# GQA rotary embedding: the half-swap moves from a TensorE permutation matmul to SBUF-to-SBUF DMAs

A Trainium2 kernel in raw Bass, reviewed for correctness before it was run.

## The reference

~~~python
import math
import jax, jax.numpy as jnp
from jax import lax
import numpy as np
D_MODEL = 1024
BATCH = 1
SEQ = 512
DEPTH = 2
GRID_W = 64
Q_BLOCK = 128
NORM_EPS = 1e-6
ROPE_THETA = 10000.0
HY_D = 256
HY_ORDER = 2
HY_EMB = 33
HY_BANDS = (HY_EMB - 1) // 2
HY_FILTER_HIDDEN = 64
HY_DECAY_TARGET = 1e-2
HY_FAST_DECAY_PCT = 0.3
HY_SLOW_DECAY_PCT = 1.5
GQA_HEADS = 8
GQA_KV_HEADS = 2
GQA_HEAD_DIM = 64
MLA_HEADS = 4
MLA_Q_RANK = 256
MLA_KV_RANK = 128
MLA_NOPE_DIM = 64
MLA_ROPE_DIM = 32
MLA_V_DIM = 64
D_MIX = HY_D + GQA_HEADS * GQA_HEAD_DIM + MLA_HEADS * MLA_V_DIM
D_FF = 2816
IN_SPLITS = ((HY_ORDER + 1) * HY_D, GQA_HEADS * GQA_HEAD_DIM, GQA_KV_HEADS * GQA_HEAD_DIM,
             GQA_KV_HEADS * GQA_HEAD_DIM, MLA_Q_RANK, MLA_KV_RANK, MLA_ROPE_DIM)
D_IN = 1952
kernel_name = 'hybrid_hyena_gqa_mla_encoder'
F32 = jnp.float32
def rms_norm(x, g):
    xf = x.astype(F32)
    y = xf * lax.rsqrt(jnp.mean(xf * xf, axis=-1, keepdims=True) + NORM_EPS)
    return (y * g.astype(F32)).astype(x.dtype)
def dwconv3(x, w, b):
    xp = jnp.pad(x, ((0, 0), (1, 1), (0, 0)))
    return xp[:, :-2] * w[0] + xp[:, 1:-1] * w[1] + xp[:, 2:] * w[2] + b
def axial_rope_tables(row_idx, col_idx, rot_dim):
    n_axis = rot_dim // 4
    inv = ROPE_THETA ** (-jnp.arange(n_axis, dtype=F32) / n_axis)
    ang = jnp.concatenate([row_idx[:, None].astype(F32) * inv,
                           col_idx[:, None].astype(F32) * inv], axis=-1)
    return jnp.cos(ang), jnp.sin(ang)
def apply_rope(x, cos, sin):
    x1, x2 = jnp.split(x.astype(F32), 2, axis=-1)
    return jnp.concatenate([x1 * cos - x2 * sin, x1 * sin + x2 * cos], axis=-1).astype(x.dtype)
def hyena_position_features(L):
    t = jnp.linspace(0.0, 1.0, L, dtype=F32)[:, None]
    w = 2.0 * math.pi * jnp.arange(L, dtype=F32)[:, None] / L
    f = jnp.linspace(1e-4, HY_BANDS - 1, HY_BANDS, dtype=F32)[None, :]
    z = jnp.concatenate([t, jnp.cos(f * w), -jnp.sin(f * w)], axis=-1)
    max_decay = math.log(HY_DECAY_TARGET) / HY_FAST_DECAY_PCT
    min_decay = math.log(HY_DECAY_TARGET) / HY_SLOW_DECAY_PCT
    deltas = jnp.linspace(min_decay, max_decay, HY_D, dtype=F32)
    window = jnp.exp(-t * jnp.abs(deltas)[None, :])
    return z, window
def hyena_filters(z, window, w1, b1, f1, w2, b2, f2, w3):
    h = jnp.sin(f1.astype(F32) * (z @ w1.astype(F32) + b1.astype(F32)))
    h = jnp.sin(f2.astype(F32) * (h @ w2.astype(F32) + b2.astype(F32)))
    h = (h @ w3.astype(F32)).reshape(-1, HY_ORDER, 2, HY_D)
    return h * window[:, None, None, :]
def bidir_fftconv(u, h_fwd, h_bwd, skip):
    L = u.shape[1]
    k = jnp.concatenate([h_fwd, h_bwd[::-1]], axis=0)
    uf = jnp.fft.rfft(u.astype(F32), n=2 * L, axis=1)
    kf = jnp.fft.rfft(k, axis=0)
    y = jnp.fft.irfft(uf * kf[None], n=2 * L, axis=1)[:, :L]
    return (y + u.astype(F32) * skip.astype(F32)).astype(u.dtype)
def hyena_mixer(u, conv_w, conv_b, filters, skip):
    uc = dwconv3(u, conv_w, conv_b)
    v, x1, x2 = jnp.split(uc, 3, axis=-1)
    z = v
    for i, gate in enumerate((x1, x2)):
        z = gate * bidir_fftconv(z, filters[:, i, 0], filters[:, i, 1], skip[i])
    return z
def gqa_attention(q, k, v, scale):
    B, L, Hq, d = q.shape
    Hkv = k.shape[2]
    G = Hq // Hkv
    nb = L // Q_BLOCK
    qb = q.reshape(B, nb, Q_BLOCK, Hkv, G, d).transpose(1, 0, 3, 4, 2, 5)
    def one_block(qi):
        s = jnp.einsum('bkgqd,bskd->bkgqs', qi, k, preferred_element_type=F32) * scale
        p = jax.nn.softmax(s, axis=-1).astype(v.dtype)
        return jnp.einsum('bkgqs,bskd->bkgqd', p, v)
    o = lax.map(one_block, qb)
    return o.transpose(1, 0, 4, 2, 3, 5).reshape(B, L, Hq * d)
def mla_attention(q_nope, q_pe, k_nope, k_pe, v, scale):
    B, L, H, dn = q_nope.shape
    dr = q_pe.shape[-1]
    dv = v.shape[-1]
    nb = L // Q_BLOCK
    qn = q_nope.reshape(B, nb, Q_BLOCK, H, dn).transpose(1, 0, 3, 2, 4)
    qr = q_pe.reshape(B, nb, Q_BLOCK, H, dr).transpose(1, 0, 3, 2, 4)
    def one_block(args):
        qn_i, qr_i = args
        s = (jnp.einsum('bhqd,bshd->bhqs', qn_i, k_nope, preferred_element_type=F32)
             + jnp.einsum('bhqr,bsr->bhqs', qr_i, k_pe, preferred_element_type=F32)) * scale
        p = jax.nn.softmax(s, axis=-1).astype(v.dtype)
        return jnp.einsum('bhqs,bshd->bhqd', p, v)
    o = lax.map(one_block, (qn, qr))
    return o.transpose(1, 0, 3, 2, 4).reshape(B, L, H * dv)
def setup_inputs(seed: int = 0) -> dict:
    key = jax.random.key(seed)
    ks = jax.random.split(key, 30)
    def nrm(k, shape, scale):
        return jax.random.normal(k, shape, F32) * scale
    def gain(k, n):
        return 1.0 + 0.05 * jax.random.normal(k, (DEPTH, n), F32)
    hy_cols = (HY_ORDER + 1) * HY_D
    return {
        'x': nrm(ks[0], (BATCH, SEQ, D_MODEL), 1.0),
        'mix_pre_norm': gain(ks[1], D_MODEL),
        'w_in': nrm(ks[2], (DEPTH, D_MODEL, D_IN), D_MODEL ** -0.5),
        'hy_conv_w': nrm(ks[3], (DEPTH, 3, hy_cols), 3 ** -0.5),
        'hy_conv_b': nrm(ks[4], (DEPTH, hy_cols), 0.01),
        'hy_filt_w1': nrm(ks[5], (DEPTH, HY_EMB, HY_FILTER_HIDDEN), HY_EMB ** -0.5),
        'hy_filt_b1': nrm(ks[6], (DEPTH, HY_FILTER_HIDDEN), 0.1),
        'hy_filt_freq1': gain(ks[7], HY_FILTER_HIDDEN),
        'hy_filt_w2': nrm(ks[8], (DEPTH, HY_FILTER_HIDDEN, HY_FILTER_HIDDEN), HY_FILTER_HIDDEN ** -0.5),
        'hy_filt_b2': nrm(ks[9], (DEPTH, HY_FILTER_HIDDEN), 0.1),
        'hy_filt_freq2': gain(ks[10], HY_FILTER_HIDDEN),
        'hy_filt_w3': nrm(ks[11], (DEPTH, HY_FILTER_HIDDEN, HY_ORDER * 2 * HY_D), HY_FILTER_HIDDEN ** -0.5),
        'hy_skip': nrm(ks[12], (DEPTH, HY_ORDER, HY_D), 0.5),
        'gqa_q_norm': gain(ks[13], GQA_HEAD_DIM),
        'gqa_k_norm': gain(ks[14], GQA_HEAD_DIM),
        'mla_q_a_norm': gain(ks[15], MLA_Q_RANK),
        'mla_w_uq': nrm(ks[16], (DEPTH, MLA_Q_RANK, MLA_HEADS * (MLA_NOPE_DIM + MLA_ROPE_DIM)), MLA_Q_RANK ** -0.5),
        'mla_kv_a_norm': gain(ks[17], MLA_KV_RANK),
        'mla_w_ukv': nrm(ks[18], (DEPTH, MLA_KV_RANK, MLA_HEADS * (MLA_NOPE_DIM + MLA_V_DIM)), MLA_KV_RANK ** -0.5),
        'hy_out_norm': gain(ks[19], HY_D),
        'gqa_out_norm': gain(ks[20], GQA_HEADS * GQA_HEAD_DIM),
        'mla_out_norm': gain(ks[21], MLA_HEADS * MLA_V_DIM),
        'w_out': nrm(ks[22], (DEPTH, D_MIX, D_MODEL), D_MIX ** -0.5),
        'mix_post_norm': gain(ks[23], D_MODEL),
        'ffn_pre_norm': gain(ks[24], D_MODEL),
        'w_up': nrm(ks[25], (DEPTH, D_MODEL, 2 * D_FF), D_MODEL ** -0.5),
        'ffn_conv_w': nrm(ks[26], (DEPTH, 3, 2 * D_FF), 3 ** -0.5),
        'ffn_conv_b': nrm(ks[27], (DEPTH, 2 * D_FF), 0.01),
        'w_down': nrm(ks[28], (DEPTH, D_FF, D_MODEL), D_FF ** -0.5),
        'ffn_post_norm': gain(ks[29], D_MODEL),
    }
def reference(x, mix_pre_norm, w_in, hy_conv_w, hy_conv_b, hy_filt_w1, hy_filt_b1, hy_filt_freq1,
              hy_filt_w2, hy_filt_b2, hy_filt_freq2, hy_filt_w3, hy_skip, gqa_q_norm, gqa_k_norm,
              mla_q_a_norm, mla_w_uq, mla_kv_a_norm, mla_w_ukv, hy_out_norm, gqa_out_norm,
              mla_out_norm, w_out, mix_post_norm, ffn_pre_norm, w_up, ffn_conv_w, ffn_conv_b,
              w_down, ffn_post_norm):
    B, L, _ = x.shape
    rows = L // GRID_W
    row_idx = jnp.broadcast_to(jnp.arange(rows)[:, None], (rows, GRID_W)).reshape(L)
    col_idx = jnp.broadcast_to(jnp.arange(GRID_W)[None, :], (rows, GRID_W)).reshape(L)
    cos_g, sin_g = axial_rope_tables(row_idx, col_idx, GQA_HEAD_DIM)
    cos_m, sin_m = axial_rope_tables(row_idx, col_idx, MLA_ROPE_DIM)
    z_pos, window = hyena_position_features(L)
    offsets = [int(o) for o in np.cumsum(IN_SPLITS)[:-1]]
    for l in range(DEPTH):
        h = rms_norm(x, mix_pre_norm[l])
        proj = h @ w_in[l]
        hy_in, gq, gk, gv, mq, mkv, mkr = jnp.split(proj, offsets, axis=-1)
        filters = hyena_filters(z_pos, window, hy_filt_w1[l], hy_filt_b1[l], hy_filt_freq1[l],
                                hy_filt_w2[l], hy_filt_b2[l], hy_filt_freq2[l], hy_filt_w3[l])
        y_hy = hyena_mixer(hy_in, hy_conv_w[l], hy_conv_b[l], filters, hy_skip[l])
        q = rms_norm(gq.reshape(B, L, GQA_HEADS, GQA_HEAD_DIM), gqa_q_norm[l])
        k = rms_norm(gk.reshape(B, L, GQA_KV_HEADS, GQA_HEAD_DIM), gqa_k_norm[l])
        q = apply_rope(q, cos_g[:, None, :], sin_g[:, None, :])
        k = apply_rope(k, cos_g[:, None, :], sin_g[:, None, :])
        v = gv.reshape(B, L, GQA_KV_HEADS, GQA_HEAD_DIM)
        y_gqa = gqa_attention(q, k, v, GQA_HEAD_DIM ** -0.5)
        cq = rms_norm(mq, mla_q_a_norm[l])
        qm = (cq @ mla_w_uq[l]).reshape(B, L, MLA_HEADS, MLA_NOPE_DIM + MLA_ROPE_DIM)
        q_nope, q_pe = jnp.split(qm, [MLA_NOPE_DIM], axis=-1)
        q_pe = apply_rope(q_pe, cos_m[:, None, :], sin_m[:, None, :])
        ckv = rms_norm(mkv, mla_kv_a_norm[l])
        kv = (ckv @ mla_w_ukv[l]).reshape(B, L, MLA_HEADS, MLA_NOPE_DIM + MLA_V_DIM)
        k_nope, v_m = jnp.split(kv, [MLA_NOPE_DIM], axis=-1)
        k_pe = apply_rope(mkr, cos_m, sin_m)
        y_mla = mla_attention(q_nope, q_pe, k_nope, k_pe, v_m,
                              (MLA_NOPE_DIM + MLA_ROPE_DIM) ** -0.5)
        groups = jnp.concatenate([rms_norm(y_hy, hy_out_norm[l]),
                                  rms_norm(y_gqa, gqa_out_norm[l]),
                                  rms_norm(y_mla, mla_out_norm[l])], axis=-1)
        x = x + rms_norm(groups @ w_out[l], mix_post_norm[l])
        h = rms_norm(x, ffn_pre_norm[l])
        up = dwconv3(h @ w_up[l], ffn_conv_w[l], ffn_conv_b[l])
        gate, val = jnp.split(up, 2, axis=-1)
        f = (jax.nn.gelu(gate, approximate=True) * val) @ w_down[l]
        x = x + rms_norm(f, ffn_post_norm[l])
    return x
_drawn_inputs = setup_inputs
def setup_inputs(seed=0):
    import zlib
    import numpy as np
    out = dict(_drawn_inputs(seed))
    spreads = {}
    factors = {'ffn_conv_b': 4.513}
    for name, (base, spread) in spreads.items():
        noise = np.random.default_rng([zlib.crc32(name.encode()), seed]).standard_normal(out[name].shape)
        drawn = base * np.exp(spread * noise) if base else spread * noise
        out[name] = __import__('jax').numpy.asarray(drawn.astype(out[name].dtype))
    for name, factor in factors.items():
        out[name] = (out[name] * factor).astype(out[name].dtype)
    return out
~~~

## The kernel before

This version passed the check below.

Parts that the change does not touch are left out, as marked.

~~~python
from contextlib import ExitStack
import concourse.bass as bass
import numpy as np
from concourse import mybir
F32 = mybir.dt.float32
F32R = mybir.dt.float32r
ACT = mybir.ActivationFunctionType
ALU = mybir.AluOpType
AX = mybir.AxisListType
P = 128
DM, T, DEPTH = 1024, 512, 2
DC = DM // P
TC = T // P
GRID_W = 64
EPS = 1e-6
HD, HEMB, HHID = 256, 33, 64
GH, GKV, GD = 8, 2, 64
MH, MQR, MKVR, MN, MR, MV = 4, 256, 128, 64, 32, 64
MD = MN + MR
DFF = 2816
FC = DFF // P
D_IN = 3 * HD + GH * GD + 2 * GKV * GD + MQR + MKVR + MR
NF = T // 2
WIN = -(-D_IN // P)
C_Q = 3 * HD // P
C_K = C_Q + GH * GD // P
C_V = C_K + 1
C_MQ = C_V + 1
C_MKV = C_MQ + MQR // P
C_MKR = C_MKV + 1
assert C_MKR == WIN - 1 and D_IN - C_MKR * P == MR
ITEM = 8
I_OUT = WIN
I_UP = I_OUT + DC
I_DOWN = I_UP + 2 * FC
DOWN_PARTS = [(k, min(ITEM, FC - k)) for k in range(0, FC, ITEM)]
ITEMS = I_DOWN + DC * len(DOWN_PARTS)
assert DEPTH == 2 and DEPTH * HHID == P
assert I_OUT % 2 == 0 and I_UP % 2 == 0 and I_DOWN % 2 == 0 and ITEMS % 2 == 0
PM = {}
# ... lines 41 to 45 left out
PM_A = _at
PM["ffn_w0"], PM["ffn_w1"], PM["ffn_w2"], PM["ffn_b"] = P, P + 2 * FC, 2 * P, 2 * P + 2 * FC
PM_ROWS = [PM_A, 4 * FC, 4 * FC]
PML = 3 * P
MAGIC = 1.5 * 2.0 ** 23
PI2 = (6.28125, 0.0019350051879882812, 3.019916e-07)
PI = 3.1415925
# ... lines 53 to 60 left out
def build(nc, a, out):
    ctx = ExitStack()
    with ctx:
        def sb(name, shape, dt=F32, scope=ctx):
            return scope.enter_context(nc.sbuf_tensor(name, shape, dt))
        def sem(name):
            return ctx.enter_context(nc.semaphore(name))
        xT = sb("xT", [P, DC, T])
        raw = sb("raw", [P, 2, ITEM * P])
        wh = sb("wh", [P, 2, ITEM * P], F32R)
        wl = sb("wl", [P, 2, ITEM * P], F32R)
        ident = sb("ident", [P, P])
        ones = sb("ones", [P, P])
        b64 = sb("b64", [P, P])
        perm_g = sb("perm_g", [P, P])
        rope = sb("rope", [P, 5, T])
        rbc = sb("rbc", [P, T])
        std = sb("std", [P, T])
        rr = sb("rr", [P, 2, T])
        sq = sb("sq", [P, 2, T])
        acc = sb("acc", [P, T])
        yt = sb("yt", [P, 2, T])
        pad = sb("pad", [P, 2, T + 2])
        cv = sb("cv", [P, 2, T])
# ... lines 85 to 123 left out
        with ExitStack() as s:
            TF = sb("TF", [P, 2, 2, T], F32, s)
            TI = sb("TI", [P, 2, 4, NF], F32, s)
            KP = sb("KP", [P, 2, 2, T], F32, s)
            KM = sb("KM", [P, 2, 2, T], F32, s)
# ... lines 129 to 158 left out
            qpe = sb("qpe", [P, T], F32, s)
            krs = sb("krs", [P, T], F32, s)
        probT = [probT0[:], probT1[:], uc[:, 2:6, :]]
        ysave = probT0
        groot = [rbc[:], cv[:, 1, :], rbc[:]]
        ps = ctx.enter_context(nc.psum_tensor("ps", [P, 8, T], F32))
        S = {}
        for name in (
                "ident_in", "fconst_in", "fw2_in", "const_in", "x_in0", "x_in1", "x_in2", "x_in3", "par_in", "w3_in",
                "filt_in", "tab_in", "mla_in", "raw0", "raw1", "kr_in", "mk_in", "mq_in", "out_sem",
                "raw_ok", "const_ok", "x_tr", "x_first", "fst_tr", "par_tr", "par_ok", "f_mm", "f_arg", "f_sin",
                "hi_ready", "lo_ready", "pe_item",
                "x_new", "gh_ready", "gl_ready", "xsq", "xsq_used", "xstat", "rbc_ready",
                "ysq", "ysq_used", "ycopy", "stat_post", "rms_post", "t_ready",
                "evac", "conv1", "conv_done", "nsq", "nstat", "nstd", "nrm", "nperm", "roped", "vtr", "vcopy", "khi", "klo",
                "fc_mm", "fc_done", "fd_mm", "fd_copy", "fd_done",
                "ha_mm", "hu_copy", "he_mm", "ho_mm", "he_copy", "h_prod", "hc_mm", "h_done",
                "q2hi", "q2lo", "s_tile", "nmax", "p_ready", "pt_tile", "pt_act", "pt_dve", "pv", "den_inv", "inv_wide",
                "inv_tile", "inv_copy", "y_pair", "q_roped",
# ... lines 178 to 182 left out
        dve_self = S["dve_self"]
        block = ctx.enter_context(nc.Block())
        def one(w, lay):
            return w[bass.ds(lay, 1)]
        SQ_BANKS = [(2, 6), (0, 1)]
        STAT_BANK = [0, 2]
        LAG = 4
        W_BANK = [0, 1, 3] + [(t - 3) % 2 for t in range(3, WIN - 2)] + [4, 5]
        ROOT_BANK = [2] * 6 + [6]
        GROUPS = [(uc, 0, 2, 0), (qf, 0, 4, 2), (cq, 0, 2, 6)]
        B7 = [("n", 0), ("n", 1), ("pe", 0), ("k", 0), ("k", 1)] + [("v", i) for i in range(TC)]
        B7_FIRST = {0: 0, 1: 1, 3: 3}
        B7_SECOND = {1: 2, 3: 4, 5: 5, 6: 6, 7: 8}
        B7_FIRST[7] = 7
        B7_STAT = 5
        HEADS = GH + MH
        PAIRS = HEADS // 2
        SCALE = MD ** -0.5
        @block.sync
        def _(sp):
# ... lines 203 to 206 left out
            w_up = a["w_up"].rearrange("l (c p) n -> l p c n", p=P)
            w_down = a["w_down"].rearrange("l (c p) n -> l p c n", p=P)
            def item(lay, n, src, tiles=ITEM, cols=P):
                slot = item.slot
                item.slot = 1 - slot
                sp.wait_ge(S["lo_ready"], lay * ITEMS + n + 1)
                dst = raw[:, slot, :].rearrange("p (c n) -> p c n", n=P)[:, 0:tiles, 0:cols]
                sp.dma_start(dst, src.rearrange("o p c n -> (o p) c n")).then_inc(S[f"raw{slot}"], 16)
            item.slot = 0
            def x_quarter(i):
                cols = slice(i * DM // 4, (i + 1) * DM // 4)
                sp.dma_start(xio[:, :, cols], tok[:, :, cols]).then_inc(S[f"x_in{i}"], 16)
            x_quarter(0)
            sp.dma_start(zT[:], a["c_z"]).then_inc(S["fconst_in"], 16)
            sp.dma_start(fw1[:], a["hy_filt_w1"].rearrange("l k n -> k l n")).then_inc(S["fconst_in"], 16)
            for i, n in enumerate(("hy_filt_b1", "hy_filt_freq1", "hy_filt_b2", "hy_filt_freq2")):
                sp.dma_start(fst[i:i + 1, :], a[n].rearrange("(o l) n -> o (l n)", o=1)).then_inc(S["fconst_in"], 16)
            x_quarter(1)
            x_quarter(2)
# ... lines 226 to 228 left out
            for l in range(DEPTH):
                at = slice(l * HHID, (l + 1) * HHID)
                sp.dma_start(fw2[at, at], a["hy_filt_w2"][l]).then_inc(S["fw2_in"], 16)
            stage = pstage[:].rearrange("p (l t) n -> p t l n", t=3)
            g0 = PM["g_out"]
# ... lines 234 to 244 left out
            for n, m in (("gqa_q_norm", "gq"), ("gqa_k_norm", "gk")):
                for half in range(2):
                    sp.dma_start(stage[PM[m]:PM[m] + 1, 0, :, half * GD:(half + 1) * GD],
                                 a[n].rearrange("(o l) n -> o l n", o=1)).then_inc(S["par_in"], 16)
            item(0, 1, w_in[0:1, :, :, P:2 * P])
            for l in range(DEPTH):
                for lo in range(0, 4 * HD, T):
                    sp.dma_start(w3[l * HHID:(l + 1) * HHID, l, lo:lo + T], a["hy_filt_w3"][l][:, lo:lo + T]
                                 ).then_inc(S["w3_in"], 16)
            for dst, src in ((b64, "c_b64"), (perm_g, "c_perm_g"), (rope, "c_rope")):
                sp.dma_start(dst[:], a[src]).then_inc(S["const_in"], 16)
            sp.wait_ge(S["par_ok"], 3 * DEPTH)
            sp.wait_ge(S["f_sin"], 2)
            for lay in range(DEPTH):
                sp.wait_ge(S["x_new"], lay * 2 * DC + DC)
                sp.dma_start(win[:], a["c_win"]).then_inc(S["filt_in"], 16)
                for i in range(2, 4):
                    item(lay, i, w_in[bass.ds(lay, 1), :, :, i * P:(i + 1) * P])
                sp.dma_start(TF[:], a["c_tf"]).then_inc(S["tab_in"], 16)
                sp.dma_start(TI[:], a["c_ti"]).then_inc(S["tab_in"], 16)
                for i in range(4, WIN - 3, 2):
                    for j in range(2):
                        item(lay, i + j, w_in[bass.ds(lay, 1), :, :, bass.ds((i + j) * P, P)])
                for i in range(WIN - 2, WIN):
                    w = min(P, D_IN - i * P)
                    item(lay, i, w_in[bass.ds(lay, 1), :, :, i * P:i * P + w], cols=w)
                sp.wait_ge(S["h_prod"], lay * 2 + 2)
                uq = a["mla_w_uq"][lay].rearrange("(c p) (h n) -> c p h n", p=P, h=MH)
                for c in range(2):
                    sp.dma_start(uqr[:, c, 0:MH * MN].rearrange("p (h n) -> p h n", h=MH), uq[c, :, :, 0:MN]
                                 ).then_inc(S["mla_in"], 16)
                    for half in range(2):
                        at, n0 = MH * (MN + half * MR // 2), MN + half * MR // 2
                        sp.dma_start(uqr[:, c, at:at + MH * MR // 2].rearrange("p (h n) -> p h n", h=MH),
                                     uq[c, :, :, n0:n0 + MR // 2]).then_inc(S["mla_in"], 16)
                uk = a["mla_w_ukv"][lay].rearrange("p (h two n) -> two p h n", h=MH, two=2)
                for two in range(2):
                    sp.dma_start(ukr[:, two * MH * MN:(two + 1) * MH * MN].rearrange("p (h n) -> p h n", h=MH), uk[two]
                                 ).then_inc(S["mla_in"], 16)
                for i in range(2):
                    item(lay, I_OUT + i, w_out[bass.ds(lay, 1), :, :, i * P:(i + 1) * P])
                sp.wait_ge(S["evac"], lay * WIN + WIN)
                for half in range(2):
                    to, src = MN + half * MR // 2, MN + (1 - half) * MR // 2
                    sp.dma_start(krs[to:to + MR // 2, :], kr[src:src + MR // 2, :]).then_inc(S["kr_in"], 16)
                for i in range(2, 4):
                    item(lay, I_OUT + i, w_out[bass.ds(lay, 1), :, :, i * P:(i + 1) * P])
                sp.wait_ge(S["roped"], lay * 6 + 6)
                for hh in range(MH):
                    sp.dma_start(mkf[MN:MD, hh, :], kr[MN:MD, :]).then_inc(S["mk_in"], 16)
                sp.wait_ge(S["q_roped"], lay + 1)
                for hh in range(MH):
                    for half in range(2):
                        to, src = MN + half * MR // 2, (half * MH + hh) * MR // 2
                        sp.dma_start(mqf[to:to + MR // 2, hh, :], qpe[src:src + MR // 2, :]).then_inc(S["mq_in"], 16)
                for i in range(4, DC - 1, 2):
                    for j in range(2):
# ... lines 302 to 314 left out
            for c in range(0, DC, 2):
                cols = slice(c * P, (c + 2) * P)
                sp.wait_ge(S["o_copy"], c + 2)
                sp.dma_start(res[:, :, cols], xout[:, :, cols]).then_inc(S["out_sem"], 16)
            sp.wait_ge(S["out_sem"], 16 * (DC // 2))
        @block.gpsimd
        def _(pool):
# ... lines 322 to 330 left out
            def lo(g, slot):
                pool.wait_ge(S["hi_ready"], g + 1)
                nc.gpsimd.tensor_tensor(wl[:, slot, :], raw[:, slot, :], wh[:, slot, :].bitcast(F32),
                                        ALU.subtract).then_inc(S["lo_ready"], 1)
            def add(lay, b):
                for c in range(1, DC):
                    pool.wait_ge(S["t_ready"], (lay * 2 + b) * DC + c + 1)
                    nc.gpsimd.tensor_tensor(xT[:, c, :], xT[:, c, :], tb[:, c, :], ALU.add).then_inc(S["x_new"], 1)
            lo(0, 0)
            lo(1, 1)
# ... lines 341 to 372 left out
        def _(act):
            A = nc.scalar.activation
# ... lines 375 to 379 left out
            C = Chain(act, S["act_self"])
            def inverse_root(dst, tmp, src, width, bias=True):
                if bias:
                    C.do(A(tmp, src, ACT.Ln, bias=eps[:, 0:1], scale=1.0 / width))
# ... lines 384 to 411 left out
            def post(lay, b):
                act.wait_ge(S["stat_post"], lay * 2 + b + 1)
                inverse_root(rr[:, 0, :], std[:], ps[:, STAT_BANK[b], :], DM).then_inc(S["rms_post"], 1)
            def sines(k):
                act.wait_ge(S["f_arg"], k + 1)
                A(h1[:] if k == 0 else h2[:, 1:T + 1], arg[:, 0, :], ACT.Sin).then_inc(S["f_sin"], 1)
            for c in range(DC):
                act.wait_ge(S["x_tr"], c + 1)
# ... lines 420 to 435 left out
            for lay in range(DEPTH):
# ... lines 437 to 443 left out
                nsq_n = [0]
                def squares(i, src):
                    act.wait_ge(S["evac"], lay * WIN + i + 1)
                    k = nsq_n[0]
                    nsq_n[0] += 1
                    if k >= 2:
                        act.wait_ge(S["nstat"], lay * 7 + {2: 1, 3: 2, 4: 3, 5: 4, 6: 5, 7: 6}[k])
                    A(sq[:, k % 2, :], src, ACT.Square).then_inc(S["nsq"], 1)
                def root(k, width):
                    if k:
                        act.wait_ge(S["nrm"], lay * 7 + k)
                    act.wait_ge(S["nstat"], lay * 7 + k + 1)
                    inverse_root(rr[:, 0, :], std[:], ps[:, ROOT_BANK[k], :], width).then_inc(S["nstd"], 1)
                def khi():
                    act.wait_ge(S["roped"], lay * 6 + 5)
                    for kv in range(GKV):
                        rows = slice(kv * GD, (kv + 1) * GD)
                        for half in range(2):
                            A(ka[half * GD:(half + 1) * GD, kv, :], cv[rows, 0, :], ACT.Copy, scale=GD ** -0.5).then_inc(S["khi"], 1)
                def q_hi(h):
                    rows = slice((h % 2) * GD, (h % 2 + 1) * GD)
                    if h >= 2:
                        act.wait_ge(S["s_tile"], lay * 4 * HEADS + 4 * (h - 1))
                    A(q2[rows, h % 2, :], qf[rows, h // 2, :], ACT.Copy).then_inc(S["q2hi"], 1)
                def filt_copy(k):
                    act.wait_ge(S["fd_mm"], lay * 8 + 2 * k + 1)
                    if k:
                        act.wait_ge(S["fd_done"], lay * 4 + k)
                    A(yt[:, 0, :], ps[:, 4 + 2 * (k % 2), :], ACT.Copy).then_inc(S["fd_copy"], 1)
                def u_copy(o):
                    act.wait_ge(S["ha_mm"], lay * 2 + o + 1)
# ... lines 475 to 626 left out
                for j in range(FC):
# ... lines 628 to 637 left out
                    act.wait_ge(S["f_conv"], r * 2 + 1)
                    A(gact[:], cv[:, 0, :], ACT.Gelu_apprx_tanh).then_inc(S["f_gelu"], 1)
                    if j < FC - 1:
                        hi(lay, j * 2 + (I_UP + 5), 1)
# ... lines 642 to 660 left out
        def _(pe):
            mm = nc.tensor.matmul
            def filt_layer(k):
                w, x = (fw1[:].rearrange("k l n -> k (l n)"), zT[:]) if k == 0 else (fw2[:], h1[:])
                mm(ps[:, 6, :], w, x, start=True, stop=True).then_inc(S["f_mm"], 1)
            pe.sem_inc(S["pe_item"], 2)
            pe.wait_ge(S["ident_in"], 16)
# ... lines 668 to 690 left out
            def x_stat(q):
                pe.wait_ge(S["xsq_used"], q * DC + DC)
                mm(ps[:, SQ_BANKS[q % 2][0], :], ones[:], acc[:], start=True, stop=True).then_inc(S["xstat"], 1)
            def stat_post(lay, b):
                pe.wait_ge(S["ysq_used"], (lay * 2 + b + 1) * (DC - 1))
# ... lines 696 to 698 left out
                pe.wait_ge(S["ysq"], (lay * 2 + b + 1) * DC)
                mm(ps[:, bank, :], ones[:], sq[:, (DC - 1) % 2, :], start=False, stop=True).then_inc(S["stat_post"], 1)
            def tiles(lay, n, slot, bank, tile_n, rh, rl, k0, start, stop, cols=P, gate=None, ks=None):
                g = lay * ITEMS + n
                pe.wait_ge(S["hi_ready"], g + 1)
# ... lines 704 to 733 left out
            for lay in range(DEPTH):
                def item(t):
                    if 3 <= t < WIN - 2:
                        pe.wait_ge(S["evac"], lay * WIN + (t - 2 if t < 5 else t - 1))
                    cols = min(P, D_IN - t * P)
                    def gate(k):
# ... lines 740 to 742 left out
                def filt_taps(j):
                    par_, c = divmod(j, 2)
                    if j == 0:
                        pe.wait_ge(S["filt_in"], lay * 16 + 16)
                        pe.wait_ge(S["w3_in"], 16 * 2 * DEPTH)
                    if j >= 2:
# ... lines 749 to 757 left out
                def filt_spec(k):
                    b = 4 + 2 * (k % 2)
                    if k == 0:
                        pe.wait_ge(S["tab_in"], lay * 32 + 32)
                        pe.wait_ge(S["fc_done"], lay * 4 + 4)
                    if k >= 2:
# ... lines 764 to 783 left out
                def h_forward(o):
                    pe.wait_ge(S["hu_copy"], lay * 2 + o + 1)
                    for par_ in range(2):
                        for k in range(4):
                            b = (6 if par_ == 0 else 4) + k // 2
                            for c in range(2):
                                ins = mm(ps[:, b, (k % 2) * HD:(k % 2 + 1) * HD], TF[:, par_, c, k * P:(k + 1) * P],
                                         ut[:, 2 * par_ + c, :], start=(c == 0), stop=(c == 1))
                        ins.then_inc(S["he_mm" if par_ == 0 else "ho_mm"], 1)
                def h_inverse(o):
                    pe.wait_ge(S["h_prod"], lay * 2 + o + 1)
                    for cc in range(2):
                        for par_ in range(2):
                            spec = fa if par_ == 0 else fb
                            for k in range(4):
                                ri, fc = divmod(k, 2)
                                lo = fc * HD + cc * P
                                ins = mm(ps[:, 6 + cc, par_ * NF:(par_ + 1) * NF], spec[:, ri, lo:lo + P],
                                         TI[:, par_, k, :], start=(k == 0), stop=(k == 3))
                    ins.then_inc(S["hc_mm"], 1)
                def stat(k, chunks, weights, first_sq):
                    pe.wait_ge(S["nsq"], lay * 8 + first_sq + len(chunks))
                    pe.wait_ge(S["const_in"], 16 * 3)
                    if k:
                        pe.wait_ge(S["nstd"], lay * 7 + k)
                    for n, s_ in enumerate(chunks):
                        ins = mm(ps[:, ROOT_BANK[k], :], weights[:], sq[:, s_, :], start=(n == 0), stop=(n == len(chunks) - 1))
                    ins.then_inc(S["nstat"], 1)
                def permute(k, src):
                    pe.wait_ge(S["nrm"], lay * 7 + k + 1)
                    if k:
                        pe.wait_ge(S["roped"], lay * 6 + k)
                    mm(ps[:, 3, :], perm_g[:], src, start=True, stop=True).then_inc(S["nperm"], 1)
                def scores(h):
                    for qc in range(TC):
                        cols = slice(qc * P, (qc + 1) * P)
                        if h == 0:
                            if qc == 0:
                                pe.wait_ge(S["evac"], lay * WIN + WIN - 2)
                            if qc == 2:
                                pe.wait_ge(S["nstd"], lay * 7 + 6)
                            if qc == 3:
# ... lines 826 to 838 left out
                        else:
                            if h == GH and qc == 0:
                                pe.wait_ge(S["b7_free"], lay * len(B7) + B7_STAT)
                                pe.wait_ge(S["mk_in"], (lay + 1) * 16 * MH)
                                pe.wait_ge(S["mq_in"], (lay + 1) * 16 * 2 * MH)
                            mm(ps[:, qc, :], mqf[0:MD, h - GH, cols], mkf[0:MD, h - GH, :], start=True, stop=True) \
                                .then_inc(S["s_tile"], 1)
                first_pair(lay, lay * 2, 0, (0, 1))
                for t in range(2, WIN):
# ... lines 848 to 868 left out
                        filt_taps(2)
                        filt_taps(3)
                    if t == 4:
                        filt_spec(0)
                        filt_spec(1)
                    if t == 10:
                        h_turn(1)
                    if C_Q <= t - 1 <= C_K:
                        stat(t - 1 - C_Q, [(t - 1 - C_Q) % 2], b64, t - 1 - C_Q)
                    if C_Q <= t - 3 < C_K:
                        permute(t - 3 - C_Q, qf[:, t - 3 - C_Q, :])
                    if t - 3 == C_K:
                        permute(4, cv[:, 0, :])
                    if t == C_V + 3:
                        pe.wait_ge(S["evac"], lay * WIN + C_V + 1)
                        pe.wait_ge(S["roped"], lay * 6 + 5)
                        for s_ in range(TC):
                            ins = nc.tensor.transpose(ps[:, 3, s_ * P:(s_ + 1) * P], cv[:, 1, s_ * P:(s_ + 1) * P], ident[:])
                        ins.then_inc(S["vtr"], 1)
                    if t == C_MQ + 2:
                        stat(5, [1, 0], ones, 5)
                pe.wait_ge(S["h_done"], lay * 2 + 2)
                stat(6, [1], ones, 7)
                def group(g):
# ... lines 893 to 899 left out
                    pe.wait_ge(S["gsq_used"], lay * DC + GROUPS[g][3] + n)
                    mm(ps[:, 7, :], ones[:], acc[:], start=True, stop=True).then_inc(S["gstat"], 1)
                def bank7(k):
                    kind, i = B7[k]
# ... lines 904 to 929 left out
                def turn(h, tiles_):
# ... lines 931 to 933 left out
                    for sc in tiles_:
                        if sc >= 2 or h:
                            k = (lay * HEADS + h) * 2 + sc // 2
                            pe.wait_ge(S["pt_act" if sc % 2 == 0 else "pt_dve"], k)
                        if sc == 0 and h % 2 and h >= 3:
                            pe.wait_ge(S["inv_copy"], lay * PAIRS + h // 2)
# ... lines 940 to 1032 left out
        def _(dve):
            V = Chain(dve, dve_self)
# ... lines 1035 to 1040 left out
            def ysum(lay, b, m):
                dve.wait_ge(S["ysq"], (lay * 2 + b) * DC + m + 1)
                if m == 0:
                    copy(acc[:], sq[:, 0, :]).then_inc(S["ysq_used"], 1)
                else:
                    dve.wait_ge(S["ysq_used"], (lay * 2 + b) * (DC - 1) + m)
                    tt(acc[:], acc[:], sq[:, m % 2, :], ALU.add).then_inc(S["ysq_used"], 1)
            def xsum(q):
                for c in range(DC):
                    dve.wait_ge(S["xsq"], q * DC + c + 1)
                    x2 = ps[:, SQ_BANKS[q % 2][c % 2], :]
                    if c == 0:
                        copy(acc[:], x2).then_inc(S["xsq_used"], 1)
                    else:
                        dve.wait_ge(S["xsq_used"], q * DC + c)
                        tt(acc[:], acc[:], x2, ALU.add).then_inc(S["xsq_used"], 1)
            def step(lay, b, gain, c):
                y = ysave[:, c, :] if c < 4 else ps[:, c, :]
                stt(out=tb[:, c, :], in0=y, scalar=pm[:, bass.ds(lay * PML + (gain + c), 1)], in1=rr[:, 0, :],
                    op0=ALU.mult, op1=ALU.mult).then_inc(S["t_ready"], 1)
                if c == 0:
                    dve.wait_ge(S["t_ready"], (lay * 2 + b) * DC + 1)
                    tt(xT[:, 0, :], xT[:, 0, :], tb[:, 0, :], ALU.add).then_inc(S["x_new"], 1)
            def sine_arg(k):
                dve.wait_ge(S["f_mm"], k + 1)
# ... lines 1066 to 1085 left out
            for lay in range(DEPTH):
                col = lay * PML
                def par(name, i=0, rows=slice(0, P)):
                    return pm[rows, bass.ds(col + (PM[name] + i), 1)]
                def evac(t, dst, rows=P):
                    dve.wait_ge(S["pe_item"], lay * ITEMS + t + 3)
                    if 2 <= t < C_Q:
# ... lines 1093 to 1096 left out
                    else:
                        tt(dst, ps[0:rows, W_BANK[t], :], rbc[0:rows, :], ALU.mult).then_inc(S["evac"], 1)
                def conv(i):
                    dve.wait_ge(S["conv1"], lay * 6 + i + 1)
# ... lines 1101 to 1103 left out
                    stt(out=u, in0=pad[:, i % 2, 2:T + 2], scalar=par("hy_w", 12 + i), in1=u, op0=ALU.mult,
                        op1=ALU.add).then_inc(S["conv_done"], 1)
                def taps(j):
                    dve.wait_ge(S["fc_mm"], lay * 4 + j + 1)
# ... lines 1108 to 1115 left out
                    V.do(tt(hsum[:, j, :], yt[:, 0, :], yt[:, 1, :], ALU.add))
                    tt(hdif[:, j, :], yt[:, 0, :], yt[:, 1, :], ALU.subtract).then_inc(S["fc_done"], 1)
                    V.join()
                def spectrum(k):
# ... lines 1120 to 1125 left out
                    tt(KM[:, ri, :, fc * HD:(fc + 1) * HD], e_, o_, ALU.subtract).then_inc(S["fd_done"], 1)
                def times(x, kk, o, dst):
                    kre = kk[:, 0:1, o, :].to_broadcast([P, 2, T])
                    kim = kk[:, 1:2, o, :].to_broadcast([P, 2, T])
# ... lines 1130 to 1159 left out
                def norm(k, parts):
                    dve.wait_ge(S["nstd"], lay * 7 + k + 1)
                    for n, (x, g) in enumerate(parts):
                        ins = stt(out=x, in0=x, scalar=g, in1=rr[:, 0, :], op0=ALU.mult, op1=ALU.mult)
                        if n == len(parts) - 1:
                            ins.then_inc(S["nrm"], 1)
                        else:
                            V.do(ins)
                            V.join()
                    dve.wait_ge(S["nrm"], lay * 7 + k + 1)
                def rotate(k, x, rows, table, bank=3):
                    dve.wait_ge(S["nperm"], lay * 5 + k + 1)
                    dve.wait_ge(S["const_in"], 16 * 3)
                    V.do(tt(yt[rows, 0, :], x, rope[rows, table, :], ALU.mult))
                    V.do(tt(yt[rows, 1, :], ps[rows, bank, :], rope[rows, table + 1, :], ALU.mult))
                    V.join()
                    tt(x, yt[rows, 0, :], yt[rows, 1, :], ALU.add).then_inc(S["roped"], 1)
                def klo():
                    for kv in range(GKV):
                        rows = slice(kv * GD, (kv + 1) * GD)
                        for half in range(2):
                            dve.wait_ge(S["khi"], lay * 4 + 2 * kv + 2)
                            stt(out=kb[half * GD:(half + 1) * GD, kv, :], in0=cv[rows, 0, :], scalar=GD ** -0.5,
                                in1=ka[rows, kv, :].bitcast(F32), op0=ALU.mult, op1=ALU.subtract).then_inc(S["klo"], 1)
                def mla_lo(k):
                    dst, src, hi_ = ((uql, uqr, uqh), (ukl, ukr, ukh), (cql, cq, cqh), (ckl, ckv, ckh))[k]
                    dve.wait_ge(S["mhi"], lay * 4 + k + 1)
                    tt(dst[:], src[:], hi_[:].bitcast(F32), ALU.subtract).then_inc(S["mlo"], 1)
                def maxima(h):
                    for qc in range(TC):
                        dve.wait_ge(S["s_tile"], (lay * HEADS + h) * 4 + qc + 1)
                        nc.vector.reduce_max(nm[:, h % 2, qc:qc + 1], ps[:, qc, :], AX.X, negate=True).then_inc(S["nmax"], 1)
                everything = slice(0, P)
                if lay == 0:
                    for c in range(DC):
                        operand_lo(0, PM["mix_pre"], c)
                xsum(lay * 2)
                taps(0)
                dve.wait_ge(S["rbc_ready"], lay * 2 + 1)
                for t in range(WIN):
                    if t == 5:
                        spectrum(2)
# ... lines 1202 to 1236 left out
                    if t == 7:
                        h_second(0)
                    if t == 11:
                        h_second(1)
                    if C_Q <= t - 2 < C_K:
                        norm(t - 2 - C_Q, [(qf[:, t - 2 - C_Q, :], par("gq"))])
                    if t - 2 == C_K:
                        norm(4, [(cv[:, 0, :], par("gk"))])
                    if C_Q <= t - 3 < C_K:
                        rotate(t - 3 - C_Q, qf[:, t - 3 - C_Q, :], everything, 0)
                    if t - 3 == C_K:
                        rotate(4, cv[:, 0, :], everything, 0)
                    if t == C_V + 3:
                        dve.wait_ge(S["vtr"], lay + 1)
                        copy(vg[:], ps[:, 3, :].rearrange("p (s n) -> p s n", s=TC)).then_inc(S["vcopy"], 1)
                    if t == 4:
                        spectrum(0)
                        spectrum(1)
                    if t == 6:
                        h_first(0)
                mla_lo(0)
                mla_lo(2)
                def group_sum(k):
                    g = 0 if k < 2 else 1 if k < 6 else 2
                    dve.wait_ge(S["gsq"], lay * DC + k + 1)
                    if k == GROUPS[g][3]:
                        if g:
                            dve.wait_ge(S["gstat"], lay * 3 + g)
                        copy(acc[:], sq[:, k % 2, :]).then_inc(S["gsq_used"], 1)
                    else:
                        dve.wait_ge(S["gsq_used"], lay * DC + k)
                        tt(acc[:], acc[:], sq[:, k % 2, :], ALU.add).then_inc(S["gsq_used"], 1)
                def group_norm(g):
                    src, _, n, c0 = GROUPS[g]
# ... lines 1271 to 1274 left out
                def group_lo(g):
                    src, _, n, c0 = GROUPS[g]
                    for c in range(n):
                        dve.wait_ge(S["ygh"], lay * DC + c0 + c + 1)
                        tt(yl[:, c0 + c, :], src[:, c, :], yh[:, c0 + c, :].bitcast(F32), ALU.subtract).then_inc(S["ygl"], 1)
                def pt_copy(h, sc):
                    dve.wait_ge(S["pt_tile"], (lay * HEADS + h) * 4 + sc + 1)
# ... lines 1282 to 1284 left out
                def rotate_kr():
                    rows = slice(MN, MD)
                    dve.wait_ge(S["kr_in"], (lay + 1) * 32)
                    V.do(tt(yt[rows, 0, :], kr[rows, :], rope[rows, 2, :], ALU.mult))
                    V.do(tt(yt[rows, 1, :], krs[rows, :], rope[rows, 4, :], ALU.mult))
                    V.join()
                    tt(kr[rows, :], yt[rows, 0, :], yt[rows, 1, :], ALU.add).then_inc(S["roped"], 1)
                    V.join()
                def bank7(k):
# ... lines 1294 to 1299 left out
                    elif kind == "pe":
# ... lines 1301 to 1304 left out
                        nc.vector.sem_inc(S["b7_free"], 1)
                        tt(qpe[:], yt[:, 0, :], yt[:, 1, :], ALU.add).then_inc(S["q_roped"], 1)
                        V.join()
                    elif kind == "k":
# ... lines 1309 to 1317 left out
                def pair_out(p):
# ... lines 1319 to 1322 left out
                    dve.wait_ge(S["inv_copy"], lay * PAIRS + p + 1)
                    tt(dst, ps[:, 6, :], rr[:, p % 2, :], ALU.mult).then_inc(S["y_pair"], 1)
                for h in range(HEADS):
                    if h + 1 < HEADS:
# ... lines 1327 to 1383 left out
                for j in range(FC):
# ... lines 1385 to 1388 left out
                    def f_conv(k):
# ... lines 1390 to 1394 left out
                        stt(out=c, in0=pad[:, k, 2:T + 2], scalar=pm[:, bass.ds(col + j + (PM["ffn_w2"] + k * FC), 1)],
                            in1=c, op0=ALU.mult, op1=ALU.add).then_inc(S["f_conv"], 1)
                    f_evac(0)
                    f_evac(1)
# ... lines 1399 to 1403 left out
                    dve.wait_ge(S["f_conv"], r * 2 + 2)
                    tt(fprod[:], gact[:], cv[:, 1, :], ALU.mult).then_inc(S["f_prod"], 1)
                f_low(FC - 1)
                for m in range(DC - 1):
# ... lines 1408 to 1410 left out
                    if c < DC:
                        step(lay, 1, PM["ffn_post"], c)
                    if c >= 2 and lay < DEPTH - 1:
                        operand_lo(lay * 2 + 2, col + PML + PM["mix_pre"], c - 2)
                V.join()
def constants():
    c = {}
    c["c_ident"] = np.eye(P, dtype=np.float32)
    c["c_b64"] = np.kron(np.eye(2), np.ones((GD, GD))).astype(np.float32)
    def swap(n, at, total):
        m = np.zeros((total, total), np.float32)
        for i in range(n):
            m[at + n + i, at + i] = -1.0
            m[at + i, at + n + i] = 1.0
        return m
    c["c_perm_g"] = swap(GD // 2, 0, P) + swap(GD // 2, GD, P)
    rows, cols = np.divmod(np.arange(T), GRID_W)
    def angles(rot):
        n = rot // 4
        inv = (np.float32(10000.0) ** (-np.arange(n, dtype=np.float32) / np.float32(n))).astype(np.float32)
        ang = np.concatenate([rows[:, None].astype(np.float32) * inv, cols[:, None].astype(np.float32) * inv], -1)
        return ang.astype(np.float64)
    rope = np.zeros((P, 5, T), np.float32)
    g, m = angles(GD), angles(MR)
    for i in range(4):
        rope[i * GD // 2:(i + 1) * GD // 2, 0] = np.cos(g).T
        rope[i * GD // 2:(i + 1) * GD // 2, 1] = np.sin(g).T
    r = MR // 2
    for i in range(P // r):
        rope[i * r:(i + 1) * r, 2] = np.cos(m).T
        rope[i * r:(i + 1) * r, 3] = np.sin(m).T if i < MH else -np.sin(m).T
    rope[MN:MN + r, 4] = -np.sin(m).T
    rope[MN + r:MD, 4] = np.sin(m).T
    c["c_rope"] = rope
    bands = (HEMB - 1) // 2
    t = np.linspace(0.0, 1.0, T, dtype=np.float32)[:, None]
# ... lines 1447 to 1468 left out
NAMES = ['x', 'mix_pre_norm', 'w_in', 'hy_conv_w', 'hy_conv_b', 'hy_filt_w1', 'hy_filt_b1', 'hy_filt_freq1',
# ... lines 1470 to 1472 left out
def kernel(**inputs):
# ... lines 1474 to 1478 left out
    aps = {n: nc.dram_tensor(n, v.shape, F32, kind="ExternalInput").ap() for n, v in arrays.items()}
    out = nc.dram_tensor("out", (1, T, DM), F32, kind="ExternalOutput").ap()
# ... lines 1481 to 1484 left out
~~~

## The change

The rotary embedding of the GQA queries and keys needs each head's two 32-row halves exchanged. The earlier version did this with a matmul against `perm_g` into PSUM bank 3. This version has the sync engine copy the four 32-row blocks of each normalised chunk crosswise into one of two idle buffers, `rr[:, 1, :]` and `acc`. The sign of the rotation moves into the sine table. TensorE loses five fp32 matmuls per layer, and the permutation constant, its SBUF tile and its load disappear.

~~~diff
--- before.py
+++ after.py
@@ -71,9 +71,8 @@
         wl = sb("wl", [P, 2, ITEM * P], F32R)
         ident = sb("ident", [P, P])
         ones = sb("ones", [P, P])
         b64 = sb("b64", [P, P])
-        perm_g = sb("perm_g", [P, P])
         rope = sb("rope", [P, 5, T])
         rbc = sb("rbc", [P, T])
         std = sb("std", [P, T])
         rr = sb("rr", [P, 2, T])
@@ -164,9 +163,9 @@
         ps = ctx.enter_context(nc.psum_tensor("ps", [P, 8, T], F32))
         S = {}
         for name in (
                 "ident_in", "fconst_in", "fw2_in", "const_in", "x_in0", "x_in1", "x_in2", "x_in3", "par_in", "w3_in",
-                "filt_in", "tab_in", "mla_in", "raw0", "raw1", "kr_in", "mk_in", "mq_in", "out_sem",
+                "filt_in", "tab_in", "mla_in", "raw0", "raw1", "sw_in0", "sw_in1", "kr_in", "mk_in", "mq_in", "out_sem",
                 "raw_ok", "const_ok", "x_tr", "x_first", "fst_tr", "par_tr", "par_ok", "f_mm", "f_arg", "f_sin",
                 "hi_ready", "lo_ready", "pe_item",
                 "x_new", "gh_ready", "gl_ready", "xsq", "xsq_used", "xstat", "rbc_ready",
                 "ysq", "ysq_used", "ycopy", "stat_post", "rms_post", "t_ready",
@@ -188,8 +187,9 @@
         STAT_BANK = [0, 2]
         LAG = 4
         W_BANK = [0, 1, 3] + [(t - 3) % 2 for t in range(3, WIN - 2)] + [4, 5]
         ROOT_BANK = [2] * 6 + [6]
+        SWAP = [rr[:, 1, :], acc[:]]
         GROUPS = [(uc, 0, 2, 0), (qf, 0, 4, 2), (cq, 0, 2, 6)]
         B7 = [("n", 0), ("n", 1), ("pe", 0), ("k", 0), ("k", 1)] + [("v", i) for i in range(TC)]
         B7_FIRST = {0: 0, 1: 1, 3: 3}
         B7_SECOND = {1: 2, 3: 4, 5: 5, 6: 6, 7: 8}
@@ -212,8 +212,18 @@
                 sp.wait_ge(S["lo_ready"], lay * ITEMS + n + 1)
                 dst = raw[:, slot, :].rearrange("p (c n) -> p c n", n=P)[:, 0:tiles, 0:cols]
                 sp.dma_start(dst, src.rearrange("o p c n -> (o p) c n")).then_inc(S[f"raw{slot}"], 16)
             item.slot = 0
+            def swap_halves(lay, k):
+                x = qf[:, k, :] if k < C_K - C_Q else cv[:, 0, :]
+                sp.wait_ge(S["nrm"], lay * 7 + k + 1)
+                if k >= 2:
+                    sp.wait_ge(S["roped"], lay * 6 + k - 1)
+                half = GD // 2
+                for b in range(P // half):
+                    o = b + 1 - 2 * (b % 2)
+                    sp.dma_start(SWAP[k % 2][b * half:(b + 1) * half, :], x[o * half:(o + 1) * half, :]
+                                 ).then_inc(S[f"sw_in{k % 2}"], 16)
             def x_quarter(i):
                 cols = slice(i * DM // 4, (i + 1) * DM // 4)
                 sp.dma_start(xio[:, :, cols], tok[:, :, cols]).then_inc(S[f"x_in{i}"], 16)
             x_quarter(0)
@@ -250,9 +260,9 @@
             for l in range(DEPTH):
                 for lo in range(0, 4 * HD, T):
                     sp.dma_start(w3[l * HHID:(l + 1) * HHID, l, lo:lo + T], a["hy_filt_w3"][l][:, lo:lo + T]
                                  ).then_inc(S["w3_in"], 16)
-            for dst, src in ((b64, "c_b64"), (perm_g, "c_perm_g"), (rope, "c_rope")):
+            for dst, src in ((b64, "c_b64"), (rope, "c_rope")):
                 sp.dma_start(dst[:], a[src]).then_inc(S["const_in"], 16)
             sp.wait_ge(S["par_ok"], 3 * DEPTH)
             sp.wait_ge(S["f_sin"], 2)
             for lay in range(DEPTH):
@@ -264,11 +274,15 @@
                 sp.dma_start(TI[:], a["c_ti"]).then_inc(S["tab_in"], 16)
                 for i in range(4, WIN - 3, 2):
                     for j in range(2):
                         item(lay, i + j, w_in[bass.ds(lay, 1), :, :, bass.ds((i + j) * P, P)])
+                        if i + j >= C_Q + 4:
+                            swap_halves(lay, i + j - C_Q - 4)
                 for i in range(WIN - 2, WIN):
                     w = min(P, D_IN - i * P)
                     item(lay, i, w_in[bass.ds(lay, 1), :, :, i * P:i * P + w], cols=w)
+                    if i == C_K + 4:
+                        swap_halves(lay, 4)
                 sp.wait_ge(S["h_prod"], lay * 2 + 2)
                 uq = a["mla_w_uq"][lay].rearrange("(c p) (h n) -> c p h n", p=P, h=MH)
                 for c in range(2):
                     sp.dma_start(uqr[:, c, 0:MH * MN].rearrange("p (h n) -> p h n", h=MH), uq[c, :, :, 0:MN]
@@ -802,19 +816,14 @@
                                          TI[:, par_, k, :], start=(k == 0), stop=(k == 3))
                     ins.then_inc(S["hc_mm"], 1)
                 def stat(k, chunks, weights, first_sq):
                     pe.wait_ge(S["nsq"], lay * 8 + first_sq + len(chunks))
-                    pe.wait_ge(S["const_in"], 16 * 3)
+                    pe.wait_ge(S["const_in"], 16 * 2)
                     if k:
                         pe.wait_ge(S["nstd"], lay * 7 + k)
                     for n, s_ in enumerate(chunks):
                         ins = mm(ps[:, ROOT_BANK[k], :], weights[:], sq[:, s_, :], start=(n == 0), stop=(n == len(chunks) - 1))
                     ins.then_inc(S["nstat"], 1)
-                def permute(k, src):
-                    pe.wait_ge(S["nrm"], lay * 7 + k + 1)
-                    if k:
-                        pe.wait_ge(S["roped"], lay * 6 + k)
-                    mm(ps[:, 3, :], perm_g[:], src, start=True, stop=True).then_inc(S["nperm"], 1)
                 def scores(h):
                     for qc in range(TC):
                         cols = slice(qc * P, (qc + 1) * P)
                         if h == 0:
@@ -874,12 +883,8 @@
                     if t == 10:
                         h_turn(1)
                     if C_Q <= t - 1 <= C_K:
                         stat(t - 1 - C_Q, [(t - 1 - C_Q) % 2], b64, t - 1 - C_Q)
-                    if C_Q <= t - 3 < C_K:
-                        permute(t - 3 - C_Q, qf[:, t - 3 - C_Q, :])
-                    if t - 3 == C_K:
-                        permute(4, cv[:, 0, :])
                     if t == C_V + 3:
                         pe.wait_ge(S["evac"], lay * WIN + C_V + 1)
                         pe.wait_ge(S["roped"], lay * 6 + 5)
                         for s_ in range(TC):
@@ -1166,15 +1171,15 @@
                         else:
                             V.do(ins)
                             V.join()
                     dve.wait_ge(S["nrm"], lay * 7 + k + 1)
-                def rotate(k, x, rows, table, bank=3):
-                    dve.wait_ge(S["nperm"], lay * 5 + k + 1)
-                    dve.wait_ge(S["const_in"], 16 * 3)
-                    V.do(tt(yt[rows, 0, :], x, rope[rows, table, :], ALU.mult))
-                    V.do(tt(yt[rows, 1, :], ps[rows, bank, :], rope[rows, table + 1, :], ALU.mult))
+                def rotate(k, x):
+                    dve.wait_ge(S[f"sw_in{k % 2}"], (lay * (3 - k % 2) + k // 2 + 1) * 64)
+                    dve.wait_ge(S["const_in"], 16 * 2)
+                    V.do(tt(yt[:, 0, :], x, rope[:, 0, :], ALU.mult))
+                    V.do(tt(yt[:, 1, :], SWAP[k % 2], rope[:, 1, :], ALU.mult))
                     V.join()
-                    tt(x, yt[rows, 0, :], yt[rows, 1, :], ALU.add).then_inc(S["roped"], 1)
+                    tt(x, yt[:, 0, :], yt[:, 1, :], ALU.add).then_inc(S["roped"], 1)
                 def klo():
                     for kv in range(GKV):
                         rows = slice(kv * GD, (kv + 1) * GD)
                         for half in range(2):
@@ -1188,9 +1193,8 @@
                 def maxima(h):
                     for qc in range(TC):
                         dve.wait_ge(S["s_tile"], (lay * HEADS + h) * 4 + qc + 1)
                         nc.vector.reduce_max(nm[:, h % 2, qc:qc + 1], ps[:, qc, :], AX.X, negate=True).then_inc(S["nmax"], 1)
-                everything = slice(0, P)
                 if lay == 0:
                     for c in range(DC):
                         operand_lo(0, PM["mix_pre"], c)
                 xsum(lay * 2)
@@ -1242,11 +1246,11 @@
                         norm(t - 2 - C_Q, [(qf[:, t - 2 - C_Q, :], par("gq"))])
                     if t - 2 == C_K:
                         norm(4, [(cv[:, 0, :], par("gk"))])
                     if C_Q <= t - 3 < C_K:
-                        rotate(t - 3 - C_Q, qf[:, t - 3 - C_Q, :], everything, 0)
+                        rotate(t - 3 - C_Q, qf[:, t - 3 - C_Q, :])
                     if t - 3 == C_K:
-                        rotate(4, cv[:, 0, :], everything, 0)
+                        rotate(4, cv[:, 0, :])
                     if t == C_V + 3:
                         dve.wait_ge(S["vtr"], lay + 1)
                         copy(vg[:], ps[:, 3, :].rearrange("p (s n) -> p s n", s=TC)).then_inc(S["vcopy"], 1)
                     if t == 4:
@@ -1416,15 +1420,8 @@
 def constants():
     c = {}
     c["c_ident"] = np.eye(P, dtype=np.float32)
     c["c_b64"] = np.kron(np.eye(2), np.ones((GD, GD))).astype(np.float32)
-    def swap(n, at, total):
-        m = np.zeros((total, total), np.float32)
-        for i in range(n):
-            m[at + n + i, at + i] = -1.0
-            m[at + i, at + n + i] = 1.0
-        return m
-    c["c_perm_g"] = swap(GD // 2, 0, P) + swap(GD // 2, GD, P)
     rows, cols = np.divmod(np.arange(T), GRID_W)
     def angles(rot):
         n = rot // 4
         inv = (np.float32(10000.0) ** (-np.arange(n, dtype=np.float32) / np.float32(n))).astype(np.float32)
@@ -1433,9 +1430,9 @@
     rope = np.zeros((P, 5, T), np.float32)
     g, m = angles(GD), angles(MR)
     for i in range(4):
         rope[i * GD // 2:(i + 1) * GD // 2, 0] = np.cos(g).T
-        rope[i * GD // 2:(i + 1) * GD // 2, 1] = np.sin(g).T
+        rope[i * GD // 2:(i + 1) * GD // 2, 1] = np.sin(g).T if i % 2 else -np.sin(g).T
     r = MR // 2
     for i in range(P // r):
         rope[i * r:(i + 1) * r, 2] = np.cos(m).T
         rope[i * r:(i + 1) * r, 3] = np.sin(m).T if i < MH else -np.sin(m).T
~~~

## The check

The check is the build for the chip, then a run in the instruction-level simulator with its race detector on. The run must end, and the outputs must be finite and agree with the reference within bounds. The ways it can end:

A. it passes
B. a data race: two accesses to the same memory (SBUF, PSUM or DRAM) that nothing orders, a PSUM bank conflict among them
C. a semaphore race: a wait that different increments can meet, or an increment or clear that is not ordered with a wait and can change what the wait sees
D. deadlock or hang: instructions wait on each other for ever, whether the build finds the cycle, the simulator stops, or the run times out
E. NaN or inf turns up in an output or on the way
F. wrong values: finite, but they differ from the reference by more than the check allows
G. a read of memory that was never written or still holds another tile's data, or an access out of bounds
H. the build refuses the kernel: no space, an operand or instruction that the hardware rules do not allow, or a check of the builder such as low-precision accumulation
I. the chip stops the program with an error

## The review, before the run

Constants used below: `C_Q`=6, `C_K`=10, `C_V`=11, `WIN`=16. The chunks are k=0..3 (`qf`) and k=4 (`cv[:, 0, :]`).

**Deadlock through the sync queue.** SP now blocks on DVE between weight loads. Its order is item 10, swap 0, item 11, swap 1, item 12, swap 2, item 13, swap 3, item 14, swap 4, item 15.
- Swap k needs `norm(k)`, which DVE runs at t=8+k, and for k>=2 also `rotate(k-2)` at t=7+k. Neither needs a weight item beyond 9+k, apart from the Hyena steps treated below.
- `rotate(k)` runs at t=9+k. Swap k comes right after item 10+k, whose slot wait appears to be the low half of item 8+k. That is finished before evac 9+k.
- ACT's hidden order matters, because `hi` of item 11+k now depends on `root(k)`. That `hi` needs PE item 9+k, which follows `stat(k+1)` at t=8+k. That stat waits for `nstd` from `root(k)`, so for k<=3 the old kernel already forced the order. For k=4 it rests on ACT's loop being uniform.
- `h_second(1)` precedes `norm(3)` at DVE t=11. The removed `permute(3)` at PE t=12 waited for `norm(3)`, so the PE work feeding `h_second(1)` must already come before it. That needs items up to 12, and item 13 is issued after swap 2.

**SWAP[1] = acc.** DVE writes it in `xsum` and PE reads it in `x_stat`. ACT then signals `rbc_ready`, DVE waits for it, and DVE later raises `nrm`, on which SP waits. The next writer, `group_sum`, follows `rotate(3)` on the same engine.

**SWAP[0] = rr[:, 1, :].** Roots use only `rr[:, 0, :]`. The attention pairs write slot 1 after `khi`, which waits `roped` at `lay * 6 + 5`. In layer 1, SP's `nrm` wait follows layer 0's `pair_out` reads. Hidden scratch use of either buffer inside the Hyena steps cannot be excluded from the text.

**Buffer reuse in flight.** Swap k waits `roped >= lay * 6 + k - 1`, exactly `rotate(k-2)`. That rotate joins its SWAP read before the add that raises `roped`. The in-place write of `x` follows the `sw_in` wait, so the DMA source reads have finished.

**Counts.** Four DMAs of 16 make 64 per swap. Even k gives three swaps per layer, waited at `(3*lay + k//2 + 1) * 64`. Odd k gives two, waited at `(2*lay + k//2 + 1) * 64`. Both are full totals, which the Trainium skill ("DMA: Bandwidth & Descriptors") requires before data counts as landed. Two swaps on one semaphore never overlap. `const_in` now totals 32, and both visible waits use `16 * 2`.

**Ordering lost with `permute`.** Its `nrm` waits also held PE back before items 14 and 15, which write banks 4 and 5 without an `evac` wait. DVE reads `h_forward(1)` results from those banks. `h_inverse(1)` waits for `h_prod` and restores the order if it runs before t=14. Its call site is hidden, so this deserves the least trust. Bank 3 itself is safe: the V transposes wait for evac 12 and `roped` 5.

**Indices and signs.** `o = b + 1 - 2 * (b % 2)` maps 0,1,2,3 to 1,0,3,2 and fills all 128 rows. Even 32-row blocks get -sin times x2, odd blocks +sin times x1, matching `apply_rope`. Only `rotate` visibly uses rope table 1; the visible MLA code uses tables 2 and 4.

**Legality and numerics.** Both DVE operands start at partition 0. The DMAs step partitions only in dim 0, as the Trainium skill ("SBUF — State Buffer") asks. All dtypes are fp32, and the copy is exact.

**Leftovers.** `nperm` is declared but has no visible use. No visible line still uses `everything`, `perm_g` or the old `rotate` arguments.

Chances: A 0.73, B 0.11, C 0.02, D 0.08, E 0.005, F 0.025, G 0.01, H 0.015, I 0.005.

Forecast: A.

## The result

The version failed with a data race.

~~~text
RaceCondition: Single-core race (core 0)
WRITE(yt) without proper synchronization with prior op READ(yt) which is DVE instruction #125, but this WRITE is only synchronized with DVE instructions through #124.
Prior Instruction I-9928 : DVE TensorTensor wait:S[dve_self]>=68 out=[dt.float32@qf_set+1536:[[2048, 128], [1, 512]]] in=[dt.float32@yt_set:[[1024, 128], [1, 512]], dt.float32@yt_set+512:[[1024, 128], [1, 512]]] op=AluOpType.add  update:S[roped]++1
Current Instruction I-9933 : DVE TensorTensor wait:S[const_in]>=32 out=[dt.float32@yt_set:[[1024, 128], [1, 512]]] in=[dt.float32@cv_set:[[1024, 128], [1, 512]], dt.float32@rope_set:[[2560, 128], [1, 512]]] op=AluOpType.mult  update:S[dve_self]++1
~~~

## The repair

A later version passed the same check. Against the failing version:

~~~diff
--- before.py
+++ after.py
@@ -1169,18 +1169,20 @@
                         if n == len(parts) - 1:
                             ins.then_inc(S["nrm"], 1)
                         else:
                             V.do(ins)
                             V.join()
                     dve.wait_ge(S["nrm"], lay * 7 + k + 1)
                 def rotate(k, x):
                     dve.wait_ge(S[f"sw_in{k % 2}"], (lay * (3 - k % 2) + k // 2 + 1) * 64)
                     dve.wait_ge(S["const_in"], 16 * 2)
+                    if k:
+                        dve.wait_ge(S["roped"], lay * 6 + k)
                     V.do(tt(yt[:, 0, :], x, rope[:, 0, :], ALU.mult))
                     V.do(tt(yt[:, 1, :], SWAP[k % 2], rope[:, 1, :], ALU.mult))
                     V.join()
                     tt(x, yt[:, 0, :], yt[:, 1, :], ALU.add).then_inc(S["roped"], 1)
                 def klo():
                     for kv in range(GKV):
                         rows = slice(kv * GD, (kv + 1) * GD)
                         for half in range(2):
                             dve.wait_ge(S["khi"], lay * 4 + 2 * kv + 2)
~~~

## Why

**The two instructions.** The prior instruction reads both halves of `yt` and writes `qf_set+1536`. One chunk of `qf` is 512 elements, so 1536 is chunk 3. This is the closing add of `rotate(3)`: `tt(x, yt[:, 0, :], yt[:, 1, :], ALU.add).then_inc(S["roped"], 1)`. The current instruction reads `cv_set` and `rope_set` and writes the first half of `yt`. This is the first multiply of `rotate(4, cv[:, 0, :])`. Both run on DVE and share the scratch `yt`, so the race is a write after read on one engine.

**What ordered them before.** PE's `permute(k)` contained `if k: pe.wait_ge(S["roped"], lay * 6 + k)`. For k=4 it held the matmul until the first four rotations of the layer had finished, `rotate(3)`'s add included. `rotate(4)` then waited for that matmul: `dve.wait_ge(S["nperm"], lay * 5 + k + 1)`. The wait kept PSUM bank 3 safe, and through the same chain it also kept `yt` safe.

**What the change left.** `rotate(4)` now waits for `sw_in0` and `const_in`. Swap 4 on SP waits for `nrm` at `lay * 7 + 5` and for `roped` at `lay * 6 + k - 1`, which is `lay * 6 + 3`. That covers `rotate(2)` and not `rotate(3)`. The bound suits the two `SWAP` buffers, which alternate, but all five rotations use the same `yt`. Inside `rotate(3)`, `V.join()` stands before the add, so it covers the multiplies and not the add itself. This fits "only synchronized with DVE instructions through #124", with the add being #125.

**Why k=4.** DVE runs `norm(t-8)` at t=8..12 and `rotate(t-9)` at t=9..13.
- At t=10, 11 and 12 a `norm` stands between two rotations and ends with `dve.wait_ge(S["nrm"], lay * 7 + k + 1)`. Waiting for that later DVE instruction also covers the earlier add, since the tool counts DVE instructions "through" a number.
- `norm(4)` comes before `rotate(3)` at t=12. At t=13 there is no `norm` before `rotate(4)`.

Only this last step loses its cover. The reading for k=1..3 comes from the code and agrees with the message; no separate run tested it.

**The repair.** The added lines are `if k:` and `dve.wait_ge(S["roped"], lay * 6 + k)`. At k=4 DVE waits for `lay * 6 + 4`, which the add of `rotate(3)` supplies. A layer raises `roped` five times in `rotate` and once in `rotate_kr`, so the base of 6 per layer is right. The wait stands directly before the first write to `yt`. It is a real wait on the reader's completion, so it cures the missing order. It cannot hang, because the increments come from earlier DVE instructions. By the reading above, the waits at k=1..3 add nothing for the checker.

Nothing else differs between the failing and the passing version. The swap DMAs, the `SWAP` buffers, the sign in the rope table and the `const_in` count of 32 therefore did not need to change for the check to pass.

**Not settled.** The message does not name the layer, and both layers run this code. The instructions between I-9928 and I-9933 are not all shown. The repair without its k=1..3 waits was not run.

## On a chip

No run on a chip is shown, and the Trainium skill ("VectorE: DVE Perf Modes") measures stale same-engine data only for a read after a write, not for this write after a read. It describes the next Vector operation as starting only once the pipe has emptied, after the last input is consumed, but adds that an instruction that is not held starts earlier; harm here looks unlikely and is not excluded.

## The review in hindsight

The review did trace the removed matmul, but only in part: "Its `nrm` waits also held PE back before items 14 and 15". The deleted function held a second wait, `pe.wait_ge(S["roped"], lay * 6 + k)`, and the review never asked what that one had ordered.

Under "Buffer reuse in flight" it showed that `roped >= lay * 6 + k - 1` is "exactly `rotate(k-2)`" and accepted this, rightly, for the `SWAP` buffers. It also noted that the rotation "joins its SWAP read before the add that raises `roped`". That sentence leaves the add as the one unjoined reader of `yt`. The scratch `yt` does not appear in the review, so its reuse from one rotation to the next was not checked.

The visible code was enough to raise the doubt, though the lines left out of the DVE loop could have held another wait. Putting `lay * 6 + k` beside `lay * 6 + k - 1` shows one rotation lost. Laying out the DVE trips then shows that `norm` fills the gap at t=10..12 and nothing visible does at t=13.

The doubt about banks 4 and 5 drew the least trust, but the repaired version passes without touching them. Letter B received 0.11.

## What to carry to other kernels

When a hop through another engine is removed, list every wait that stood on it and every buffer those waits ordered, including scratch used only by the engine at the far end. A wait relaxed from the last trip to the one before it may suit a double buffer, but each single buffer used in the same step needs its own check. Program order on one engine did not satisfy the race detector here. Check the last trip separately, since a neighbouring step that orders the other trips may be absent there.
